# Weight residual split in the first pass: blocks 2 to 23 moved from GpSimd to the Vector engine, with the GpSimd loop shortened and its waits thinned

A Trainium2 kernel in raw Bass, reviewed for correctness before it was run.

## The reference

~~~python
import jax, jax.numpy as jnp
from jax import lax
import numpy as np
D_MODEL = 1024
BATCH = 1
SEQ = 2048
DEPTH = 1
DEC_BATCH = 8
DEC_SEQ = 4
PAST_LEN = 16384
PAGE_SIZE = 128
N_META = 16
W_A = D_MODEL // 2
W_B = D_MODEL - W_A
A_HEADS = 8
A_HEAD_DIM = W_A // A_HEADS
CONV_W = 4
RG_C = 8.0
B_HEADS = 4
B_DK = W_B // B_HEADS
B_DV = W_B // B_HEADS
CHUNK = 64
D_FF = 4 * D_MODEL
IN_COLS = 2 * W_A + 4 * W_B
EPS = 1e-6
F_MIN = 1e-30
kernel_name = "hymba_rglru_hgrn2_decoder_step"
def _rms(x):
    x32 = x.astype(jnp.float32)
    return x32 * lax.rsqrt(jnp.mean(x32 * x32, axis=-1, keepdims=True) + EPS)
def _rmsnorm(x, g):
    return (_rms(x) * g.astype(jnp.float32)).astype(x.dtype)
def _lin_combine(c1, c2):
    a1, b1 = c1
    a2, b2 = c2
    return a1 * a2, a2 * b1 + b2
def _hgrn2_chunk(S, q, k, v, logf):
    C = q.shape[2]
    b = jnp.cumsum(logf, axis=2)
    inter = jnp.einsum('bhck,bhkv->bhcv', q * jnp.exp(b), S)
    diff = b[:, :, :, None, :] - b[:, :, None, :, :]
    mask = jnp.tril(jnp.ones((C, C), dtype=bool))[:, :, None]
    decay = jnp.exp(jnp.where(mask, diff, 0.0)) * mask.astype(diff.dtype)
    A = jnp.einsum('bhtk,bhtsk,bhsk->bhts', q, decay, k)
    intra = jnp.einsum('bhts,bhsv->bhtv', A, v)
    b_last = b[:, :, -1:, :]
    S_new = S * jnp.exp(b_last[:, :, 0, :])[..., None] + jnp.einsum(
        'bhsk,bhsv->bhkv', k * jnp.exp(b_last - b), v)
    return S_new, inter + intra
def _hgrn2(q, k, v, logf, S0, first_len):
    Bn, H, T, _ = q.shape
    S, o_first = _hgrn2_chunk(S0, q[:, :, :first_len], k[:, :, :first_len],
                              v[:, :, :first_len], logf[:, :, :first_len])
    rest = T - first_len
    if rest == 0:
        return o_first, S
    n = rest // CHUNK
    def split(z):
        return jnp.moveaxis(z[:, :, first_len:].reshape(Bn, H, n, CHUNK, z.shape[-1]), 2, 0)
    S, o_rest = lax.scan(lambda s, xs: _hgrn2_chunk(s, *xs), S,
                         (split(q), split(k), split(v), split(logf)))
    o_rest = jnp.moveaxis(o_rest, 0, 2).reshape(Bn, H, rest, v.shape[-1])
    return jnp.concatenate([o_first, o_rest], axis=2), S
def _mixer(hn, conv_buf, h0, S0, w_in, conv_w, conv_b, w_ra, b_ra, w_rx, b_rx,
           lam, lb, gn, w_out, first_len):
    Bn, T, _ = hn.shape
    f32 = jnp.float32
    u = (hn @ w_in).astype(f32)
    xa, ga, qb, fb, ib, gb = jnp.split(
        u, [W_A, 2 * W_A, 2 * W_A + W_B, 2 * W_A + 2 * W_B, 2 * W_A + 3 * W_B], axis=-1)
    xpad = jnp.concatenate([conv_buf.astype(f32), xa], axis=1)
    cw = conv_w.astype(f32)
    xc = conv_b.astype(f32) + sum(xpad[:, j:j + T] * cw[j] for j in range(CONV_W))
    new_conv = xpad[:, T:]
    xh = xc.reshape(Bn, T, A_HEADS, A_HEAD_DIM)
    r = jax.nn.sigmoid(jnp.einsum('bthi,hij->bthj', xh, w_ra.astype(f32)) + b_ra).reshape(Bn, T, W_A)
    ig = jax.nn.sigmoid(jnp.einsum('bthi,hij->bthj', xh, w_rx.astype(f32)) + b_rx).reshape(Bn, T, W_A)
    log_a = -RG_C * r * jax.nn.softplus(-lam.astype(f32))
    a = jnp.exp(log_a)
    bt = jnp.sqrt(-jnp.expm1(2.0 * log_a)) * ig * xc
    bt = bt.at[:, 0].add(a[:, 0] * h0.astype(f32))
    _, hs = lax.associative_scan(_lin_combine, (a, bt), axis=1)
    y_a = hs * jax.nn.gelu(ga)
    h_new = hs[:, -1]
    def heads(z):
        return z.reshape(Bn, T, B_HEADS, -1).transpose(0, 2, 1, 3)
    q = heads(jax.nn.silu(qb)) * (B_DK ** -0.5)
    lbh = lb.astype(f32).reshape(B_HEADS, 1, B_DK)
    fpre = heads(fb)
    f = lbh + (1.0 - lbh) * jax.nn.sigmoid(fpre)
    logf = jnp.log(jnp.maximum(f, F_MIN))
    k = (1.0 - lbh) * jax.nn.sigmoid(-fpre)
    v = heads(ib)
    o, S_new = _hgrn2(q, k, v, logf, S0.astype(f32), first_len)
    o = o.transpose(0, 2, 1, 3)
    o = _rms(o) * gn.astype(f32) * jax.nn.silu(gb.reshape(Bn, T, B_HEADS, B_DV))
    y = jnp.concatenate([y_a, o.reshape(Bn, T, W_B)], axis=-1)
    return (y.astype(hn.dtype) @ w_out), new_conv, h_new, S_new
def setup_inputs(seed: int = 0) -> dict:
    key = jax.random.key(seed)
    ks = jax.random.split(key, 24)
    nrm = jax.random.normal
    f32 = jnp.float32
    u_a = jax.random.uniform(ks[13], (DEPTH, W_A), f32, 0.9, 0.999)
    return {
        "x_prompt": nrm(ks[0], (BATCH, SEQ, D_MODEL), f32),
        "x_sample": nrm(ks[1], (DEC_BATCH, DEC_SEQ, D_MODEL), f32),
        "state_rglru_h": 0.5 * nrm(ks[2], (DEPTH, DEC_BATCH, W_A), f32),
        "state_rglru_conv": nrm(ks[3], (DEPTH, DEC_BATCH, CONV_W - 1, W_A), f32),
        "state_hgrn2": 0.3 * nrm(ks[4], (DEPTH, DEC_BATCH, B_HEADS, B_DK, B_DV), f32),
        "meta_tokens": nrm(ks[5], (N_META, D_MODEL), f32),
        "ln_mix": 1.0 + 0.02 * nrm(ks[6], (DEPTH, D_MODEL), f32),
        "w_in": nrm(ks[7], (DEPTH, D_MODEL, IN_COLS), f32) * D_MODEL ** -0.5,
        "conv_w": nrm(ks[8], (DEPTH, CONV_W, W_A), f32) * CONV_W ** -0.5,
        "conv_b": 0.02 * nrm(ks[9], (DEPTH, W_A), f32),
        "w_rg_a": nrm(ks[10], (DEPTH, A_HEADS, A_HEAD_DIM, A_HEAD_DIM), f32) * A_HEAD_DIM ** -0.5,
        "b_rg_a": 0.02 * nrm(ks[11], (DEPTH, A_HEADS, A_HEAD_DIM), f32),
        "w_rg_x": nrm(ks[12], (DEPTH, A_HEADS, A_HEAD_DIM, A_HEAD_DIM), f32) * A_HEAD_DIM ** -0.5,
        "b_rg_x": 0.02 * nrm(ks[14], (DEPTH, A_HEADS, A_HEAD_DIM), f32),
        "rg_lambda": jnp.log(u_a / (1.0 - u_a)),
        "hgrn_lb": 0.5 * nrm(ks[15], (DEPTH, W_B), f32),
        "hgrn_norm": 1.0 + 0.02 * nrm(ks[16], (DEPTH, B_DV), f32),
        "w_out": nrm(ks[17], (DEPTH, D_MODEL, D_MODEL), f32) * D_MODEL ** -0.5,
        "ln_mlp": 1.0 + 0.02 * nrm(ks[18], (DEPTH, D_MODEL), f32),
        "w_up": nrm(ks[19], (DEPTH, D_MODEL, D_FF), f32) * D_MODEL ** -0.5,
        "w_down": nrm(ks[20], (DEPTH, D_FF, D_MODEL), f32) * D_FF ** -0.5,
        "ln_final": 1.0 + 0.02 * nrm(ks[21], (D_MODEL,), f32),
    }
def reference(x_prompt, x_sample, state_rglru_h, state_rglru_conv, state_hgrn2,
              meta_tokens, ln_mix, w_in, conv_w, conv_b, w_rg_a, b_rg_a, w_rg_x, b_rg_x,
              rg_lambda, hgrn_lb, hgrn_norm, w_out, ln_mlp, w_up, w_down, ln_final):
    f32 = jnp.float32
    lbs = jax.nn.softmax(hgrn_lb.astype(f32), axis=0)
    lb_all = jnp.clip(jnp.cumsum(lbs, axis=0) - lbs[0], 0.0, 1.0)
    meta = jnp.broadcast_to(meta_tokens.astype(x_prompt.dtype), (BATCH, N_META, D_MODEL))
    xp = jnp.concatenate([meta, x_prompt], axis=1)
    xs = x_sample
    p_conv = jnp.zeros((BATCH, CONV_W - 1, W_A), f32)
    p_h = jnp.zeros((BATCH, W_A), f32)
    p_S = jnp.zeros((BATCH, B_HEADS, B_DK, B_DV), f32)
    ph_l, pc_l, pS_l, sh_l, sc_l, sS_l = [], [], [], [], [], []
    for l in range(DEPTH):
        wl = (w_in[l], conv_w[l], conv_b[l], w_rg_a[l], b_rg_a[l], w_rg_x[l], b_rg_x[l],
              rg_lambda[l], lb_all[l], hgrn_norm[l], w_out[l])
        mp, cp, hp, Sp = _mixer(_rmsnorm(xp, ln_mix[l]), p_conv, p_h, p_S, *wl, N_META)
        ms, cs, hs, Ss = _mixer(_rmsnorm(xs, ln_mix[l]), state_rglru_conv[l], state_rglru_h[l],
                                state_hgrn2[l], *wl, xs.shape[1])
        xp = xp + mp
        xs = xs + ms
        pn = _rmsnorm(xp, ln_mlp[l])
        xp = xp + jnp.square(jax.nn.relu(pn @ w_up[l])) @ w_down[l]
        sn = _rmsnorm(xs, ln_mlp[l])
        xs = xs + jnp.square(jax.nn.relu(sn @ w_up[l])) @ w_down[l]
        ph_l.append(hp); pc_l.append(cp); pS_l.append(Sp)
        sh_l.append(hs); sc_l.append(cs); sS_l.append(Ss)
    y_prompt = _rmsnorm(xp, ln_final)[:, N_META:]
    y_sample = _rmsnorm(xs, ln_final)
    return (y_prompt, y_sample, jnp.stack(ph_l), jnp.stack(pc_l), jnp.stack(pS_l),
            jnp.stack(sh_l), jnp.stack(sc_l), jnp.stack(sS_l))
_drawn_inputs = setup_inputs
def setup_inputs(seed=0):
    import zlib
    import numpy as np
    out = dict(_drawn_inputs(seed))
    spreads = {}
    factors = {'meta_tokens': 4.618,
     'b_rg_a': 8.0,
     'b_rg_x': 8.0,
     'hgrn_norm': 6.452,
     'ln_mlp': 3.385,
     'ln_final': 2.757}
    for name, (base, spread) in spreads.items():
        noise = np.random.default_rng([zlib.crc32(name.encode()), seed]).standard_normal(out[name].shape)
        drawn = base * np.exp(spread * noise) if base else spread * noise
        out[name] = __import__('jax').numpy.asarray(drawn.astype(out[name].dtype))
    for name, factor in factors.items():
        out[name] = (out[name] * factor).astype(out[name].dtype)
    return out
~~~

## The kernel before

This version passed the check below.

Parts that the change does not touch are left out, as marked.

~~~python
from contextlib import ExitStack
import numpy as np
import concourse.bass as bass
from concourse import mybir
F32 = mybir.dt.float32
F32R = mybir.dt.float32r
I32 = mybir.dt.int32
ALU = mybir.AluOpType
ACT = mybir.ActivationFunctionType
P = 128
DM = 1024
KB = DM // P
META, SEQ = 16, 2048
NSEQ, SLEN = 8, 4
NSMP = NSEQ * SLEN
HEADS = 4
CH = 128
LEVELS = 7
TAPS = 4
FF_GROUPS = 4
EPS = 1e-6
F_MIN = 1e-30
QSCALE = float(P) ** -0.5
TH = [1024, META + SEQ - 1024 + NSMP]
NP = [1024, META + SEQ - 1024]
TAIL = NP[1] - 1024
T8 = TAIL + NSMP
TMAX = TH[1]
TILES = [[(0, 512), (512, 512)], [(0, 358), (358, 358), (716, 356)]]
NT = [2, 3]
NCH = 8
BLOCKS = 96
V, G, XA, F, Q = range(5)
GA0, OUT0, MLP0 = 20, 24, 32
OUT_ORDER = [0, 1, 2, 4, 5, 6, 7, 3]
PC = {}
# ... lines 37 to 41 left out
NPARAM = _at
def unit_no(p, blk, t):
    return p * BLOCKS * NT[0] + blk * NT[p] + t
def tile_no(p, t, b):
    return KB * (NT[0] * p + t) + b + 1
# ... lines 47 to 53 left out
RG_STEPS = [
# ... lines 55 to 60 left out
S_STEPS = [["s0", "s1", "s2", "s3", "s5", "s6", "s7"],
# ... lines 62 to 64 left out
O_STEPS = 4
PREP_STEPS = 25
PIECES = ["VT", "D"] + [f"L{l}" for l in range(1, 8)] + ["KT", "U", "O", "SS", "S1", "S2", "S3"]
SLOTS = [dict(zip(range(16), PIECES)),
         dict(zip([0, 4, 5, 6, 8, 9, 10, 12, 13, 14, 15, 16, 18, 19, 21, 22], PIECES))]
GATE_SLOT = [16, 24]
SQUARES_AFTER = {1: [0], 2: [1], 3: [2], 4: [3], 5: [4, 5], 6: [6, 7]}
RS_SLOT = [7, 1]
FINAL_SLOTS = {3: ("NF", 0), 4: ("FN", 0), 5: ("FN", 1), **{8 + b: ("FY", b) for b in range(8)}}
def schedule(p):
    out = []
    for i in range(HEADS + 1):
        blks = [5 * i + b for b in range(5)] if i < HEADS else [GA0 + c for c in range(4)]
        s = 0
        for blk in blks:
            for t in range(NT[p]):
                for half in range(2):
                    pieces = []
                    if p and i == 0 and s in FINAL_SLOTS:
                        pieces.append(FINAL_SLOTS[s])
                    if i == 0 and s == RS_SLOT[p]:
                        pieces.append(("RS", 0))
                    if i >= 1 and s in SLOTS[p]:
                        pieces.append((SLOTS[p][s], i - 1))
                    if i < HEADS and s == GATE_SLOT[p]:
                        pieces.append(("GATE", i))
                    out.append((i, blk, t, half, pieces))
                    s += 1
    return out
def aux_uses(p, name):
# ... lines 95 to 100 left out
    if name[0] == "L":
        return 1 + (p == 1 and int(name[1]) <= 4)
    if name == "U":
        return 2 + 3 * p
# ... lines 105 to 117 left out
AUX = number_aux()
def build(nc, ins, outs):
    (xT, wall, par_d, wra_d, wrx_d, h0_d, cs_d, ss_d, ident_d, mask_d, smask_d) = ins
    (y_d, hp_d, cp_d, sp_d, hs_d, csn_d, ssn_d) = outs
    kept_hi = nc.dram_tensor("kept_hi", [BLOCKS, P, DM], F32, kind="Internal").ap()
    kept_lo = nc.dram_tensor("kept_lo", [BLOCKS, P, DM], F32, kind="Internal").ap()
    with ExitStack() as ctx:
        def sb(name, shape, dt=F32, stack=ctx):
            return stack.enter_context(nc.sbuf_tensor(name, shape, dt))
        def sem(name):
            return ctx.enter_context(nc.semaphore(name))
        a_hi = sb("a_hi", [P, KB, TMAX], F32R)
        a_lo = sb("a_lo", [P, KB, TMAX], F32R)
        xy = sb("xy", [P, KB, TMAX])
        w_st = sb("w_st", [P, 2, DM])
        w_hi = sb("w_hi", [P, 2, DM], F32R)
        w_lo = sb("w_lo", [P, 2, DM], F32R)
        rs = sb("rs", [P, TMAX])
        tmp = sb("tmp", [P, 2, 512])
# ... lines 137 to 146 left out
        w_rx = sb("w_rx", [P, 4, P])
        with ExitStack() as r:
            q = sb("q", [P, TMAX], stack=r)
            k = sb("k", [P, TMAX], stack=r)
            f = sb("f", [P, TMAX], stack=r)
            v = sb("v", [P, TMAX], stack=r)
            gate = sb("gate", [P, 2, TMAX], stack=r)
            with ExitStack() as r2:
                xs = sb("xs", [P, KB, TMAX], stack=r2)
            v_tok = sb("v_tok", [P, 9, P], stack=r)
# ... lines 157 to 177 left out
        bank = [ctx.enter_context(nc.psum_tensor(f"bank{j}", [P, 512], F32)) for j in range(4)]
        aux = [ctx.enter_context(nc.psum_tensor(f"aux{j}", [P, 512], F32)) for j in range(4)]
        w_in = [sem("w_in0"), sem("w_in1")]
        w_split = sem("w_split")
        w_ready = sem("w_ready")
        w_kept = [sem("w_kept0"), sem("w_kept1")]
        w_again = [sem("w_again0"), sem("w_again1")]
        unit_done = sem("unit_done")
        bank_free = [sem(f"bank_free{j}") for j in range(4)]
        aux_done = sem("aux_done")
# ... lines 188 to 204 left out
        post_half = sem("post_half")
        zeroed = sem("zeroed")
        spread = sem("spread")
        level = sem("level")
        s_step = sem("s_step")
        s_load = sem("s_load")
        s_store = sem("s_store")
        rg_step = sem("rg_step")
        rg_act = sem("rg_act")
        o_inv = sem("o_inv")
        y_hi = sem("y_hi")
        y_ready = sem("y_ready")
        b_act = sem("b_act")
        b_lo_ready = sem("b_lo_ready")
        b_sum = sem("b_sum")
        h_sq = sem("h_sq")
        h_ready = sem("h_ready")
        f_sq = sem("f_sq")
        f_sum = sem("f_sum")
        y_out = sem("y_out")
        stored = sem("stored")
        small_out = sem("small_out")
        def evacuated(eng, u):
            eng.wait_ge(bank_free[u % 4], u // 4 + 1)
        def filled(eng, a):
            eng.wait_ge(aux_done, a + 1)
        def drained(eng, a):
            eng.wait_ge(aux_free[a % 4], a // 4 + 1)
        def col(name, j=0):
            return par[:, PC[name] + j:PC[name] + j + 1]
        def norms_before(p, which):
            return 2 * NT[0] * p + which * NT[p]
        def chunk_sets(p):
            return [(0, 4), (4, 4)] + ([(8, 1)] if p else [])
        def span(c, n=1):
            return (CH * c, CH * c + (CH * n if c < NCH else T8))
        def rows(c):
            return CH if c < NCH else T8
        block = ctx.enter_context(nc.Block())
        @block.sync
        def _(sync):
            def load(m, slot):
                sync.dma_start(w_st[:, slot, :], wall[m]).then_inc(w_in[slot], 16)
            def keep(m, slot):
                sync.dma_start(kept_hi[m], w_hi[:, slot, :].bitcast(F32)).then_inc(w_kept[slot], 16)
                sync.dma_start(kept_lo[m], w_lo[:, slot, :].bitcast(F32)).then_inc(w_kept[slot], 16)
            for j in range(2):
                load(j, j)
            with sync.Fori(0, BLOCKS // 2 - 1) as i:
                for j in range(2):
                    sync.wait_ge(w_ready, 2 * i + (j + 1))
                    load(2 * i + (2 + j), j)
                    keep(2 * i + j, j)
            for j in range(2):
                sync.wait_ge(w_ready, BLOCKS - 1 + j)
                keep(BLOCKS - 2 + j, j)
        @block.gpsimd
        def _(pool):
            pool.memset(ones[:, :], 1.0).then_inc(consts, 1)
            pool.memset(eps[:, :], EPS).then_inc(consts, 1)
            pool.memset(hprev[:, :], 0.0).then_inc(consts, 1)
            pool.memset(xhist[:, :, :], 0.0).then_inc(consts, 1)
            pool.memset(state[:, :, :], 0.0).then_inc(consts, 1)
            def split(slot, n):
                pool.wait_ge(w_split, n + 1)
                pool.tensor_tensor(w_lo[:, slot, :], w_st[:, slot, :], w_hi[:, slot, :].bitcast(F32),
                                   ALU.subtract).then_inc(w_ready, 1)
            pool.wait_ge(consts, 1)
            for j in range(2):
                split(j, j)
            with pool.Fori(1, BLOCKS // 2) as i:
                for j in range(2):
                    pool.wait_ge(w_kept[j], 32 * i)
                    pool.wait_ge(unit_done, 2 * NT[0] * i + unit_no(0, j - 1, 0))
                    split(j, 2 * i + j)
            def reload(m, slot):
                pool.dma_start(w_hi[:, slot, :], kept_hi[m]).then_inc(w_again[slot], 16)
                pool.dma_start(w_lo[:, slot, :], kept_lo[m]).then_inc(w_again[slot], 16)
            for j in range(2):
                pool.wait_ge(w_kept[j], 32 * (BLOCKS // 2))
                pool.wait_ge(unit_done, unit_no(0, BLOCKS + j - 1, 0))
                reload(j, j)
            with pool.Fori(1, BLOCKS // 2) as i:
                for j in range(2):
                    pool.wait_ge(unit_done, 2 * NT[1] * i + unit_no(1, j - 1, 0))
                    reload(2 * i + j, j)
        @block.tensor
        def _(pe):
            def weights(p, blk):
                if p:
                    pe.wait_ge(w_again[blk % 2], 32 * (blk // 2 + 1))
                else:
                    pe.wait_ge(w_ready, blk + 1)
            def half_unit(u, slot, hi, lo, c0, n, korder, half, ready=None, first=0):
                ps = bank[u % 4][:, 0:n]
                for j in range(4 * half, 4 * half + 4):
                    if ready is not None:
                        pe.wait_ge(ready, first + j)
                    kb = korder[j]
                    wh, wl = (w[:, slot, kb * P:(kb + 1) * P] for w in (w_hi, w_lo))
                    xh, xl = hi[:, kb, c0:c0 + n], lo[:, kb, c0:c0 + n]
                    pe.matmul(ps, wh, xh, start=(j == 0), stop=False)
                    pe.matmul(ps, wh, xl, start=False, stop=False)
                    mm = pe.matmul(ps, wl, xh, start=False, stop=(j == 7))
                if half:
                    mm.then_inc(unit_done, 1)
            def open_bank(a):
                if a >= 4:
                    drained(pe, a - 4)
                return aux[a % 4]
            def ones_sum(a, src, c0, n):
                pe.matmul(open_bank(a)[:, 0:n], ones[:, :], src[:, c0:c0 + n], start=True,
                          stop=True).then_inc(aux_done, 1)
            def final_sums(p):
                pe.wait_ge(f_sum, KB * sum(NT[:p + 1]))
                for t, (c0, w) in enumerate(TILES[p]):
                    ones_sum(AUX[(p, "NF", 0)] + t, rf, c0, w)
            def piece(p, name, i):
                a = AUX.get((p, name, i))
                n = 4 * p + i
                if name == "RS":
                    pe.wait_ge(consts, 5)
                    pe.wait_ge(const_in, 16 * 3)
                    pe.wait_ge(x_acc, KB * (p + 1))
                    for t, (c0, w) in enumerate(TILES[p]):
                        ones_sum(a + t, rs, c0, w)
                elif name == "NF":
                    final_sums(0)
                elif name == "VT":
                    for t in range(NT[p]):
                        evacuated(pe, unit_no(p, 5 * i + V, t))
                    for s, (c, m) in enumerate(chunk_sets(p)):
                        ps = open_bank(a + s)
                        for j in range(m):
                            lo_, hi_ = span(c + j)
                            mm = pe.transpose(ps[0:rows(c), j * P:(j + 1) * P], v[:, lo_:hi_], ident[:, :])
                        mm.then_inc(aux_done, 1)
                elif name == "D":
                    for t in range(NT[p]):
                        pe.wait_ge(post, post_no(p, 2, i, t) + 1)
                    for s, (c, m) in enumerate(chunk_sets(p)):
                        ps = open_bank(a + s)
                        for j in range(m):
                            lo_, hi_ = span(c + j)
# ... lines 349 to 351 left out
                elif name[0] == "L":
# ... lines 353 to 360 left out
                    mm.then_inc(aux_done, 1)
                    if p and lv <= 4:
                        w = T8 if lv <= 2 else TAIL
                        q8 = q[:, CH * NCH:CH * NCH + w].rearrange("p (n h x) -> p n h x", h=2, x=x)
# ... lines 365 to 430 left out
            for p in range(2):
                nt = NT[p]
                for it, blk, t, half, pieces in schedule(p):
                    u = unit_no(p, blk, t)
                    c0, w = TILES[p][t]
                    if half == 0:
                        if t == 0:
                            weights(p, blk)
                        open_unit(u)
                    half_unit(u, blk % 2, a_hi, a_lo, c0, w, natural, half, x_ready if blk == 0 else None,
                              tile_no(p, t, 0))
                    for name, i in pieces:
                        if name not in ("FN", "FY", "S1", "S2", "S3"):
                            piece(p, name, i)
                for m in range(KB):
                    blk = OUT0 + m
                    weights(p, blk)
                    for t, (c0, w) in enumerate(TILES[p]):
                        u = unit_no(p, blk, t)
                        open_unit(u)
                        for half in range(2):
                            half_unit(u, blk % 2, a_hi, a_lo, c0, w, OUT_ORDER, half, y_ready if m == 0 else None,
                                      tile_no(p, t, 0))
                pe.wait_ge(b_sum, (KB - 1) * sum(NT[:p + 1]))
# ... lines 455 to 457 left out
                hb = p * 8 * NT[0] * FF_GROUPS
                with pe.Fori(0, FF_GROUPS) as g:
                    for stage in range(2):
                        with pe.Fori(0, 2) as qd:
                            for j in range(4):
                                blk = MLP0 + 8 * stage + j
                                if p:
                                    pe.wait_ge(w_again[j % 2], 256 * g + 64 * qd + 32 * (blk // 2 + 1))
                                else:
                                    pe.wait_ge(w_ready, 16 * g + 4 * qd + (blk + 1))
                                for t, (c0, w) in enumerate(TILES[p]):
                                    lu = j * nt + t
                                    pe.wait_ge(bank_free[lu % 4], 4 * nt * g + nt * qd
                                               + (unit_no(p, MLP0 + 8 * stage, 0) // 4 + lu // 4))
                                    if stage and j == 0:
                                        pe.wait_ge(h_ready, 8 * nt * g + (hb + 7 * nt + t + 1))
                                    hi, lo = (a_hi, a_lo) if stage else (b_hi, b_lo)
                                    for half in range(2):
                                        half_unit(lu, j % 2, hi, lo, c0, w, natural, half)
            final_sums(1)
        @block.scalar
        def _(act):
# ... lines 480 to 482 left out
            def round_weights(n):
                act.wait_ge(w_in[n % 2], 16 * (n // 2 + 1))
                if n >= 2:
                    act.wait_ge(w_kept[n % 2], 32 * (n // 2))
                    act.wait_ge(unit_done, unit_no(0, n - 1, 0))
                fn(w_hi[:, n % 2, :], w_st[:, n % 2, :], ACT.Copy).then_inc(w_split, 1)
            def round_weights_mlp(g, stage, qd, j):
                n0 = MLP0 + 8 * stage + j
                act.wait_ge(w_in[j % 2], 128 * g + 32 * qd + 16 * (n0 // 2 + 1))
                act.wait_ge(w_kept[j % 2], 256 * g + 64 * qd + 32 * (n0 // 2))
                act.wait_ge(unit_done, 16 * NT[0] * g + 4 * NT[0] * qd + unit_no(0, n0 - 1, 0))
                fn(w_hi[:, j % 2, :], w_st[:, j % 2, :], ACT.Copy).then_inc(w_split, 1)
            def load_x(p, dst, b):
                x0 = TH[0] * p
# ... lines 497 to 530 left out
            def piece(p, name, i):
# ... lines 532 to 541 left out
                elif name in ("VT", "KT"):
                    dst = v_tok if name == "VT" else k_tok
                    if name == "VT" and i > 0:
                        filled(act, AUX[(p, "O", i - 1)] + 1 + p)
                    if name == "KT" and i > 0:
                        filled(act, AUX[(p, "U", i - 1)] + aux_uses(p, "U") - 1)
                    if name == "KT":
# ... lines 549 to 554 left out
                elif name == "O":
                    filled(act, a + len(chunk_sets(p)) - 1)
                    if p and i == 0:
                        act.wait_ge(stored, 16 * KB)
                    for s, (c, m) in enumerate(chunk_sets(p)):
# ... lines 560 to 562 left out
                        fn(q[:, lo_:hi_], ps, ACT.Square).then_inc(aux_free[(a + s) % 4], 1)
                    if p and i + 1 < HEADS:
                        act.wait_ge(s_step, s_at(p, i, "smul"))
                        load_state(i + 1)
# ... lines 567 to 596 left out
            def unit_fn(p, it, blk, t):
                u = unit_no(p, blk, t)
                c0, w = TILES[p][t]
                kind = blk - 5 * it if it < HEADS else None
                if kind in (G, Q):
# ... lines 602 to 605 left out
                    elif kind == Q:
                        act.wait_ge(post, post_no(p, 0, it, NT[p] - 1) + 1)
                        if p and it > 0:
                            act.wait_ge(s_store, 16 * it)
                    elif it > 0:
# ... lines 611 to 630 left out
            for p in range(2):
                th = TH[p]
                for t, (c0, w) in enumerate(TILES[p]):
                    for b in range(KB):
                        if t == 0 or p == 0:
                            act.wait_ge((x_in2 if t else x_in)[b], 16 * (1 if t else 2 * p + 1))
                        if p and b == 0 and t == 0:
                            act.wait_ge(unit_done, unit_no(1, 0, 0))
                        fn(a_hi[:, b, c0:c0 + w], xs[:, b, c0:c0 + w], ACT.Copy,
                           scale=col("ln_mix", b)).then_inc(x_hi, 1)
# ... lines 641 to 648 left out
                started = False
                for it, blk, t, half, pieces in schedule(p):
                    if p == 0 and blk and t == 0 and half == 0:
                        round_weights(blk + 1)
                    if ("RS", 0) in pieces:
                        piece(p, "RS", 0)
                        started = True
                    if half:
                        queue.append((it, blk, t))
                    while started and queue:
                        unit_fn(p, *queue.pop(0))
                    for name, i in pieces:
                        if name not in ("RS", "FN", "S1", "S2", "S3"):
                            piece(p, name, i)
                if p:
                    act.wait_ge(rg_step, rg_at(1, 3, "ncs"))
                    act.dma_start(hs_d, hout[:, :, :]).then_inc(small_out, 16)
                    act.dma_start(csn_d, ncs[:, :, :, :]).then_inc(small_out, 16)
                act.wait_ge(unit_done, unit_no(p, OUT0, 0))
                if p == 0:
                    round_weights(OUT0 + 1)
                for t, (c0, w) in enumerate(TILES[p]):
                    for n, b in enumerate(OUT_ORDER):
# ... lines 672 to 682 left out
                for m in range(KB):
                    if m and p == 0:
                        round_weights(OUT0 + m + 1)
                    for t, (c0, w) in enumerate(TILES[p]):
                        u = unit_no(p, OUT0 + m, t)
                        bu = KB * NT[0] * p + m * NT[p] + t
                        evacuated(act, u)
# ... lines 690 to 698 left out
                nt = NT[p]
                ub = unit_no(p, MLP0, 0) // 4
                def squared_relu(g, qd):
                    for j in range(4):
                        if p == 0:
                            round_weights_mlp(g, 0, qd, j + 1)
                        for t, (c0, w) in enumerate(TILES[p]):
# ... lines 706 to 709 left out
                            fn(z, z, ACT.Square).then_inc(h_sq, 1)
                with act.Fori(0, FF_GROUPS - 1) as g:
                    with act.Fori(0, 2) as qd:
                        squared_relu(g, qd)
                    if p == 0:
                        with act.Fori(0, 2) as qd:
                            for j in range(4):
                                round_weights_mlp(g, 1, qd, j + 1)
                for qd in range(2):
                    squared_relu(FF_GROUPS - 1, qd)
                if p == 0:
                    act.wait_ge(unit_done, unit_no(0, BLOCKS - KB, 0))
                    for b in range(KB):
                        load_x(1, xs, b)
                act.wait_ge(h_ready, 8 * FF_GROUPS * sum(NT[:p + 1]))
                for m in range(KB):
                    if p == 0 and m + 1 < KB:
                        round_weights(BLOCKS - KB + m + 1)
                    for t, (c0, w) in enumerate(TILES[p]):
                        evacuated(act, unit_no(p, BLOCKS - KB + m, t))
                        if m * nt + t >= 2:
                            act.wait_ge(f_sum, final_no(p, m, t) - 2)
# ... lines 732 to 749 left out
        def _(dve):
# ... lines 751 to 789 left out
            def place(p, lv, a):
# ... lines 791 to 802 left out
                parts = [(a, P, 0, CH * NCH, NCH)]
                if p and lv <= 4:
                    w = T8 if lv <= 2 else TAIL
                    parts.append((a + 1, w, CH * NCH, CH * NCH + w, 1))
# ... lines 807 to 813 left out
            def piece(p, name, i):
# ... lines 815 to 830 left out
                elif name[0] == "L":
# ... lines 832 to 834 left out
                    merge(p, n, lv).then_inc(level, 1)
                elif name == "KT" and p:
                    drained(dve, AUX[(p, "VT", i)] + 2)
                    if i > 0:
# ... lines 839 to 844 left out
                elif name == "U":
# ... lines 846 to 850 left out
                    for c in range(last):
                        u = a + c // 4
                        filled(dve, u)
                        if c % 4 == 0 and c:
                            drained(dve, u - 1)
                        else:
# ... lines 857 to 886 left out
                elif name == "GATE":
                    dve.wait_ge(rg_act, 2 * n + 1)
                    T, E, I = ta[:, 0:th], ea[:, 0:th], ig[:, 0:th]
                    rg(p, i, "u", stt(E, E, 1.0, T, ALU.add, ALU.mult))
                    rg(p, i, "a", ts(T, E, -1.0, 1.0, ALU.mult, ALU.add))
                    rg(p, i, "v", stt(E, E, 2.0, E, ALU.subtract, ALU.mult))
                    for t in range(NT[p]):
                        drained(dve, a + 2 * t + 1)
# ... lines 895 to 902 left out
                    y = xy[:, HEADS + i, :]
                    if p and i == 0:
                        dve.wait_ge(stored, 16 * KB)
                    rg(p, i, "scan", dve.tensor_tensor_scan(y[:, 0:th], T, I, hprev[:, i:i + 1], ALU.mult, ALU.add))
# ... lines 907 to 911 left out
            def read_out(p, it, blk, t):
                u = unit_no(p, blk, t)
                c0, w = TILES[p][t]
                kind = blk - 5 * it if it < HEADS else None
                ps = bank[u % 4]
                if kind == V and it > 0:
                    filled(dve, AUX[(p, "VT", it - 1)] + 1 + p)
                if kind == Q and it > 0:
                    filled(dve, AUX[(p, "SS", it - 1)] + 1 + p)
                if p and kind == G and it == 1:
                    dve.wait_ge(y_out, KB)
                if kind is None and blk > GA0:
                    dve.wait_ge(post, post_no(p, 3, blk - GA0 - 1, t) + 1)
                dve.wait_ge(unit_done, u + 1)
                if kind == XA and c0 + w > NP[p]:
                    n = NP[p] - c0
                    tt(xpad[:, TAPS - 1 + c0:TAPS - 1 + NP[p]], ps[:, 0:n], rs[:, c0:c0 + n], ALU.mult)
# ... lines 929 to 935 left out
            def finish_unit(p, it, blk, t):
# ... lines 937 to 948 left out
                elif kind == F:
                    fc, kc = f[:, c0:c0 + w], k[:, c0:c0 + w]
                    if p == 0 and it == 0 and t == 0:
                        dve.wait_ge(prep, PREP_STEPS)
                    ts(fc, fc, lbv[:, 1, it:it + 1], lbv[:, 0, it:it + 1], ALU.mult, ALU.add).then_inc(post_half, 1)
                    ts(kc, kc, lbv[:, 1, it:it + 1], None, ALU.mult)
                    dve.wait_ge(post_half, (p * 4 * NT[0]) + it * NT[p] + t + 1)
                    ts(fc, fc, F_MIN, None, ALU.max).then_inc(post, 1)
                else:
                    c = blk - GA0
                    y = xy[:, HEADS + c, c0:c0 + w]
                    tt(y, y, ge[:, c0:c0 + w], ALU.mult).then_inc(post, 1)
            def convolve(p, i):
                for t in range(NT[p]):
                    evacuated(dve, unit_no(p, 5 * i + XA, t))
                rg(p, i, "hist", dve.tensor_copy(xpad[:, 0:TAPS - 1], xhist[:, i, :]))
                def taps(out, src, names):
                    for j, name in enumerate(names):
                        wj = col("conv_w", 4 * i + j)
                        if j == 0:
                            rg(p, i, name, ts(out, src(0), wj, col("conv_b", i), ALU.mult, ALU.add))
                        else:
                            rg(p, i, name, stt(out, src(j), wj, out, ALU.mult, ALU.add))
                taps(xc[:, 0:NP[p]], lambda j: xpad[:, j:j + NP[p]], ["c0", "c1", "c2", "c3"])
                if p:
                    taps(xc[:, NP[1]:TH[1]].rearrange("p (b s) -> p b s", s=SLEN),
                         lambda j: spad[:, i, :, j:j + SLEN], ["sc0", "sc1", "sc2", "sc3"])
            lam = par[:, PC["lam"]:PC["lam"] + 4]
            lb_in = par[:, PC["lb"]:PC["lb"] + 4]
            dve.wait_ge(par_in, 16)
            prep_step(ts(sp[:, 1, :], lam, -1.0, None, ALU.mult))
            prep_step(tt(sp[:, 0, :], sp[:, 1, :], lam, ALU.max))
            prep_step(tt(lbv[:, 0, :], lb_in, lb_in, ALU.subtract))
            def rest_of_prep():
                dve.wait_ge(prep_act, 2)
                prep_step(dve.reciprocal(lbv[:, 1, :], lbv[:, 0, :]))
                prep_step(tt(lbv[:, 0, :], lbv[:, 0, :], lbv[:, 1, :], ALU.mult))
                prep_step(tt(lbv[:, 0, :], lbv[:, 0, :], lbv[:, 0, :], ALU.subtract))
                prep_step(ts(lbv[:, 0, :], lbv[:, 0, :], 0.0, 1.0, ALU.max, ALU.min))
                prep_step(ts(lbv[:, 1, :], lbv[:, 0, :], -1.0, 1.0, ALU.mult, ALU.add))
                prep_step(ts(sp[:, 2, :], sp[:, 0, :], 2.0, None, ALU.add))
                prep_step(dve.reciprocal(sp[:, 2, :], sp[:, 2, :]))
                prep_step(tt(sp[:, 0, :], sp[:, 0, :], sp[:, 2, :], ALU.mult))
                prep_step(tt(sp[:, 2, :], sp[:, 0, :], sp[:, 0, :], ALU.mult))
                prep_step(ts(sp[:, 3, :], sp[:, 2, :], 1.0 / 17, None, ALU.mult))
                for d in (15, 13, 11, 9, 7, 5, 3):
                    prep_step(stt(sp[:, 3, :], sp[:, 3, :], 1.0 / d, sp[:, 2, :], ALU.add, ALU.mult))
                prep_step(stt(sp[:, 3, :], sp[:, 3, :], 1.0, sp[:, 0, :], ALU.add, ALU.mult))
                prep_step(ts(sp[:, 3, :], sp[:, 3, :], 2.0, None, ALU.mult))
                prep_step(stt(sp[:, 1, :], sp[:, 1, :], 0.0, sp[:, 3, :], ALU.max, ALU.add))
                prep_step(ts(sp[:, 2, :], sp[:, 1, :], 4.0, None, ALU.mult))
                prep_step(ts(sp[:, 3, :], sp[:, 1, :], -8.0, None, ALU.mult))
                assert count["prep"] == PREP_STEPS
            for p in range(2):
                th, nt = TH[p], NT[p]
                for t, (c0, w) in enumerate(TILES[p]):
                    for b in range(KB):
                        dve.wait_ge(x_hi, tile_no(p, t, b))
                        stt(a_lo[:, b, c0:c0 + w], xs[:, b, c0:c0 + w], col("ln_mix", b),
                            a_hi[:, b, c0:c0 + w].bitcast(F32), ALU.mult, ALU.subtract).then_inc(x_ready, 1)
                if p == 0:
                    for b in range(KB):
                        add_input_square(0, b)
                    rest_of_prep()
                dve.wait_ge(x_ready, tile_no(p, NT[p] - 1, KB - 1))
                dve.memset(attn[:, :], 0.0).then_inc(zeroed, 1)
                dve.wait_ge(zeroed, p + 1)
                dve.wait_ge(smp_in, 16 * (1 + 4 * p))
                dve.wait_ge(consts, 5)
                pending = []
                queue = []
                started = False
                for it, blk, t, half, pieces in schedule(p):
                    names = [n_ for n_, _ in pieces]
                    if "RS" in names:
                        piece(p, "RS", 0)
                        started = True
                    if half:
                        queue.append((it, blk, t))
                    while started and queue:
                        un = queue.pop(0)
                        read_out(p, *un)
                        if un[1] == 5 * un[0] + XA and un[0] < HEADS and un[2] == nt - 1:
                            convolve(p, un[0])
                        pending.append(un)
                        if len(pending) > 1:
                            finish_unit(p, *pending.pop(0))
                    last_of_iteration = half and t == nt - 1 and blk in (5 * it + Q, GA0 + 3)
                    if last_of_iteration:
                        while pending:
                            finish_unit(p, *pending.pop(0))
                    for name, i in pieces:
                        if name not in ("RS", "NF"):
                            piece(p, name, i)
                for t, (c0, w) in enumerate(TILES[p]):
                    for n, b in enumerate(OUT_ORDER):
                        dve.wait_ge(y_hi, tile_no(p, t, n))
                        tt(a_lo[:, b, c0:c0 + w], xy[:, b, c0:c0 + w], a_hi[:, b, c0:c0 + w].bitcast(F32),
                           ALU.subtract).then_inc(y_ready, 1)
                for m in range(KB):
                    dve.wait_ge(x_in[m], 16 * (2 * p + 2))
                    for t, (c0, w) in enumerate(TILES[p]):
                        u = unit_no(p, OUT0 + m, t)
                        bu = KB * NT[0] * p + m * nt + t
                        x = xy[:, m, c0:c0 + w]
                        dve.wait_ge(unit_done, u + 1)
                        tt(x, x, bank[u % 4][:, 0:w], ALU.add).then_inc(bank_free[u % 4], 1)
                        dve.wait_ge(b_act, bu + 1)
                        stt(b_lo[:, m, c0:c0 + w], x, col("ln_mlp", m), b_hi[:, m, c0:c0 + w].bitcast(F32),
                            ALU.mult, ALU.subtract).then_inc(b_lo_ready, 1)
                        if m:
                            if m > 1:
                                dve.wait_ge(b_sum, sum_no(p, m - 1, t))
                            r_ = rs[:, c0:c0 + w]
                            tt(r_, r_, tmp[:, bu % 2, 0:w], ALU.add).then_inc(b_sum, 1)
                invert(p, 1, AUX[(p, "N2", 0)])
                ub = unit_no(p, MLP0, 0)
                hb = p * 8 * NT[0] * FF_GROUPS
                def hidden(g, qd):
                    for j in range(4):
                        for t, (c0, w) in enumerate(TILES[p]):
                            lu = j * nt + t
                            dve.wait_ge(unit_done, 16 * nt * g + 4 * nt * qd + (ub + lu + 1))
                            z = tmp[:, lu % 2, 0:w]
                            stt(z, bank[lu % 4][:, 0:w], 0.0, rs[:, c0:c0 + w], ALU.max,
                                ALU.mult).then_inc(bank_free[lu % 4], 1)
                            dve.wait_ge(h_sq, 8 * nt * g + 4 * nt * qd + (hb + lu + 1))
                            tt(a_lo[:, 4 * qd + j, c0:c0 + w], z, a_hi[:, 4 * qd + j, c0:c0 + w].bitcast(F32),
                               ALU.subtract).then_inc(h_ready, 1)
                def add_residual(g, qd, j, t):
                    c0, w = TILES[p][t]
                    lu = j * nt + t
                    dve.wait_ge(unit_done, 16 * nt * g + 4 * nt * qd + (ub + 8 * nt + lu + 1))
                    x = xy[:, 4 * qd + j, c0:c0 + w]
                    tt(x, x, bank[lu % 4][:, 0:w], ALU.add).then_inc(bank_free[lu % 4], 1)
                with dve.Fori(0, FF_GROUPS - 1) as g:
                    with dve.Fori(0, 2) as qd:
                        hidden(g, qd)
                    with dve.Fori(0, 2) as qd:
                        for j in range(4):
                            for t in range(nt):
                                add_residual(g, qd, j, t)
                for qd in range(2):
                    hidden(FF_GROUPS - 1, qd)
# ... lines 1093 to 1112 left out
def _weight_blocks(w_in, w_out, w_up, w_down):
    def blk(w, r0, c0):
        return w[r0:r0 + DM, c0:c0 + P].reshape(KB, P, P).transpose(1, 0, 2).reshape(P, DM)
    half = DM // 2
    xa0, ga0, q0, f0, v0, g0 = (half * j for j in range(6))
    out = []
    for i in range(HEADS):
        out += [blk(w_in, 0, c + P * i) for c in (v0, g0, xa0, f0, q0)]
    out += [blk(w_in, 0, ga0 + P * c) for c in range(4)]
    w_o = np.concatenate([w_out[half:], w_out[:half]], axis=0)
    out += [blk(w_o, 0, P * m) for m in range(KB)]
    for g in range(FF_GROUPS):
# ... lines 1125 to 1136 left out
def kernel(x_prompt, x_sample, state_rglru_h, state_rglru_conv, state_hgrn2, meta_tokens, ln_mix, w_in, conv_w,
           conv_b, w_rg_a, b_rg_a, w_rg_x, b_rg_x, rg_lambda, hgrn_lb, hgrn_norm, w_out, ln_mlp, w_up, w_down,
           ln_final):
    import concourse.bacc as bacc
    from concourse.bass_utils import run_bass_kernel_spmd
    A = np.asarray
# ... lines 1143 to 1175 left out
    ins = [nc.dram_tensor(f"in_{n}", a.shape, mybir.dt.from_np(a.dtype), kind="ExternalInput").ap()
           for n, a in arrays.items()]
    outputs = [nc.dram_tensor(f"out_{n}", s, F32, kind="ExternalOutput").ap() for n, s in outs.items()]
# ... lines 1179 to 1191 left out
~~~

## The change

In the first pass each weight block is stored as a rounded high part and a low residual, and GpSimd computed every residual. The change gives the residuals of blocks 2 to 23 (the input projections) to the Vector engine, which issues each one a block ahead inside its schedule loop. GpSimd keeps blocks 0 and 1, waits until all 24 early blocks are ready, and then does blocks 24 to 95. Its direct waits on `w_kept` and `unit_done` are dropped because the Scalar engine makes the same waits before it increments `w_split`.

~~~diff
--- before.py
+++ after.py
@@ -271,12 +271,11 @@
                                    ALU.subtract).then_inc(w_ready, 1)
             pool.wait_ge(consts, 1)
             for j in range(2):
                 split(j, j)
-            with pool.Fori(1, BLOCKS // 2) as i:
+            pool.wait_ge(w_ready, OUT0)
+            with pool.Fori(OUT0 // 2, BLOCKS // 2) as i:
                 for j in range(2):
-                    pool.wait_ge(w_kept[j], 32 * i)
-                    pool.wait_ge(unit_done, 2 * NT[0] * i + unit_no(0, j - 1, 0))
                     split(j, 2 * i + j)
             def reload(m, slot):
                 pool.dma_start(w_hi[:, slot, :], kept_hi[m]).then_inc(w_again[slot], 16)
                 pool.dma_start(w_lo[:, slot, :], kept_lo[m]).then_inc(w_again[slot], 16)
@@ -1018,8 +1017,13 @@
                 pending = []
                 queue = []
                 started = False
                 for it, blk, t, half, pieces in schedule(p):
+                    if p == 0 and 0 < blk < OUT0 - 1 and t == 0 and half == 0:
+                        n = blk + 1
+                        dve.wait_ge(w_split, n + 1)
+                        tt(w_lo[:, n % 2, :], w_st[:, n % 2, :], w_hi[:, n % 2, :].bitcast(F32),
+                           ALU.subtract).then_inc(w_ready, 1)
                     names = [n_ for n_, _ in pieces]
                     if "RS" in names:
                         piece(p, "RS", 0)
                         started = True
~~~

## The check

The check is the build for the chip, then a run in the instruction-level simulator with its race detector on. The run must end, and the outputs must be finite and agree with the reference within bounds. The ways it can end:

A. it passes
B. a data race: two accesses to the same memory (SBUF, PSUM or DRAM) that nothing orders, a PSUM bank conflict among them
C. a semaphore race: a wait that different increments can meet, or an increment or clear that is not ordered with a wait and can change what the wait sees
D. deadlock or hang: instructions wait on each other for ever, whether the build finds the cycle, the simulator stops, or the run times out
E. NaN or inf turns up in an output or on the way
F. wrong values: finite, but they differ from the reference by more than the check allows
G. a read of memory that was never written or still holds another tile's data, or an access out of bounds
H. the build refuses the kernel: no space, an operand or instruction that the hardware rules do not allow, or a check of the builder such as low-precision accumulation
I. the chip stops the program with an error

## The review, before the run

**Dropped waits in the Pool loop.** `split(j, 2*i+j)` still waits `w_split >= n+1`. The Scalar engine increments `w_split` only after `act.wait_ge(w_kept[n % 2], 32 * (n // 2))` and `act.wait_ge(unit_done, unit_no(0, n - 1, 0))`. The old Pool wait, `4*i + 2*(j-1)`, equals `unit_no(0, 2i+j-1, 0)`. `round_weights_mlp` gives the same numbers per trip. Overwriting `w_lo` is therefore ordered after the matmuls and the keep DMAs of block n-2, transitively. The Vector split inherits the same order. Safe.

**Coverage.** Pool does 0 and 1. The Vector engine runs for blk 1..22, so n = 2..23. Pool `Fori(12, 48)` does 24..95. That is 2 + 22 + 72 = 96 increments of `w_ready`, each block once. Safe.

**Handover from Vector to Pool.** `pool.wait_ge(w_ready, OUT0)` needs all 24 early increments, so Pool's increment for block 24 follows the Vector engine's for block 23. Safe.

**Handover from Pool to Vector.** `w_ready` now has two producers, and the meaning "value k means blocks 0..k-1 are split" holds only if their increments are ordered. Call Pool's first two P0 and P1, and the Vector engine's first D2.

- D2 waits only for `w_split >= 3`, that is for `round_weights(2)`.
- That call waits `w_in[0] >= 32`. The load of block 2 follows sync's wait for `w_ready >= 1`.
- It waits `w_kept[0] >= 32`. Keep of block 0 follows the same wait, `w_ready >= 1`.
- It waits `unit_done >= unit_no(0, 1, 0) = 2`. These are the two units of block 0, for which PE waited `w_ready >= 1`.
- The Vector engine's earlier waits (`x_hi`, `prep_act`, `x_ready`, `zeroed`, `smp_in`, `consts` among them) do not mention P1. Pool's `consts` increments precede both of its splits.
- With `RS_SLOT[0] = 7`, the Vector engine reads no unit before slot 7, while D2 sits at slot 4. No `unit_done` wait of block 1 comes first.

Nothing orders P1 before D2. The waits for `w_ready >= 2`, in PE's `weights(0, 1)` and in sync's j = 1 step, can be met by {P0, P1} or by {P0, D2}. In the second case PE reads `w_lo` slot 1 before it is written. Sync also loads block 3 over `w_st` slot 1 while Pool may still read it.

In simulated time P1 probably lands far ahead of D2, so values would be right. A detector working on ordering rather than time should still report the ambiguous wait. Before the change one in-order engine made every increment. A `dve.wait_ge(w_ready, 2)` ahead of the first Vector split would close the gap.

**Later Vector splits.** D3 follows D2 in one queue, and its Scalar chain passes through `w_ready >= 2`. The only ambiguity in the sequence comes from P1.

**Deadlock.** D(n), at the start of block n-1, waits for the Scalar engine, which waits for PE to finish block n-2. PE needs banks from block n-4 and pieces from slots already passed in the Vector order. `pending` holds only the last unit, and it is flushed at the end of each iteration. No cycle found, though some Scalar lines are not shown.

**Reuse of `w_st` and `w_hi`.** Load n+2 follows `w_ready >= n+1`. `round_weights(n+2)` waits for block n's units, which follow the split. Apart from the P1 case this is sound.

**Operands and numerics.** The operation, operands and F32R output are the same. Both inputs cover all 128 partitions, and the Trainium skill's VectorE page raises its two-input hazard only for different start quadrants. Results should match GpSimd's fp32 subtraction. No uninitialised read arises in the expected order.

**Least trust:** the first `then_inc(w_ready, 1)` on the Vector engine, unordered with Pool's `split(1, 1)`.

Chances: A 0.21, B 0.06, C 0.65, D 0.04, E 0.01, F 0.01, G 0.01, H 0.01, I 0.00.

Forecast: C.

## The result

The version failed with a semaphore race.

~~~text
SemaphoreRace: DVE (I-8969) increments semaphore 103:w_ready from 2 to 3 and is not ordered after SP (I-12157)'s wait for it >= 2, which can be met by Pool (I-110) (incremented it to 2) and also by this update: on hardware the wait may pass after either.
~~~

## The repair

A later version passed the same check. Against the failing version:

~~~diff
--- before.py
+++ after.py
@@ -1014,18 +1014,19 @@
                 dve.wait_ge(zeroed, p + 1)
                 dve.wait_ge(smp_in, 16 * (1 + 4 * p))
                 dve.wait_ge(consts, 5)
                 pending = []
                 queue = []
                 started = False
                 for it, blk, t, half, pieces in schedule(p):
                     if p == 0 and 0 < blk < OUT0 - 1 and t == 0 and half == 0:
                         n = blk + 1
+                        dve.wait_ge(w_ready, n)
                         dve.wait_ge(w_split, n + 1)
                         tt(w_lo[:, n % 2, :], w_st[:, n % 2, :], w_hi[:, n % 2, :].bitcast(F32),
                            ALU.subtract).then_inc(w_ready, 1)
                     names = [n_ for n_, _ in pieces]
                     if "RS" in names:
                         piece(p, "RS", 0)
                         started = True
                     if half:
                         queue.append((it, blk, t))
~~~

## Why

**The fault.** After the change, `w_ready` has two producers in the early blocks. Pool increments it for blocks 0 and 1 through `split(j, j)`. The Vector engine increments it for blocks 2 to 23 through the new `tt(w_lo[:, n % 2, :], ...).then_inc(w_ready, 1)`. Every reader takes the value k to mean that blocks 0 to k-1 are split. That holds only if Pool's second increment is ordered before the Vector engine's first.

**The three instructions in the message.**
- SP's wait for `>= 2` is `sync.wait_ge(w_ready, 2 * i + (j + 1))` at i = 0, j = 1. No other SP wait on this semaphore asks for 2, since the last two ask for 95 and 96.
- Pool's increment to 2 is `split(1, 1)`.
- The Vector engine's increment from 2 to 3 is its first, at blk = 1, so n = 2.

**Why nothing orders them.** The Vector split at n = 2 has one wait of its own, `w_split >= 3`, so it waits for `round_weights(2)`; the waits the review lists earlier in the Vector engine's order do not name Pool's second split. That call waits for three things.
- `w_in[0] >= 32`: the load of block 2, which SP issues after `w_ready >= 1`.
- `w_kept[0] >= 32`: the two keep DMAs of block 0, also issued after `w_ready >= 1`.
- `unit_done >= unit_no(0, 1, 0)`, which is 2: the two units of block 0, for which PE waited `w_ready >= 1`.

All of these go back to Pool's first increment and none to its second. SP's wait for 2 comes after those DMAs in SP's own order, so the Vector split is not ordered after that wait either. The wait could therefore be met by Pool's two increments, or by Pool's first and the Vector engine's first.

In the run that was stopped, Pool's increment came first: the Vector engine took the count "from 2 to 3". The report is about missing order, not about a wrong order seen.

**The repair.** It adds one line, `dve.wait_ge(w_ready, n)`, before `dve.wait_ge(w_split, n + 1)`. At n = 2 the only increments that can bring the count to 2 before the Vector split are Pool's two. The Vector engine's first increment therefore comes after `split(1, 1)`, and a count of 2 can only mean that blocks 0 and 1 are split. This is a cure, because the missing order now exists.

The new line does not place the Vector increment after SP's wait. The repaired version passed, so ordering it after Pool's increment was enough for the checker.

For n = 3 to 23 the same line waits for a count that the Vector engine's own previous split completes. The review's proposal, a single `dve.wait_ge(w_ready, 2)` before the first split, is the n = 2 case alone. It was not run, so whether the later waits are needed is not settled.

**Lines with no part in it.** The repair leaves Pool's `pool.wait_ge(w_ready, OUT0)`, the start `OUT0 // 2`, and the removal of Pool's waits on `w_kept` and `unit_done` as they were. It passes with them. The handover from the Vector engine to Pool at block 24 was guarded from the start; only the one from Pool to the Vector engine was not.

## On a chip

It could do harm, though only if Pool's `split(1, 1)` fell behind the whole of block 0's matmuls and the rounding of block 2. Then PE could use slot 1 of `w_lo` before it is written, SP could load block 3 over `w_st` slot 1 while Pool still reads it, and the keep of block 1 could store a wrong residual for the second pass. This rests on the code; the Trainium skill's overview page says engines run in parallel and synchronise only through semaphores, and no run above shows the bad order.

## The review in hindsight

The forecast was right, and the cause it named is the one in the message. The deciding step was to treat the two handovers of `w_ready` separately. The one at block 24 had an explicit wait. For the one at block 2, the review followed each wait in `round_weights(2)` back and found that all of them end at `w_ready >= 1`. It also ruled out an accidental order by noting that the Vector engine reads no unit before slot 7 while its first split sits at slot 4.

It named SP's j = 1 wait, which is the one reported, as well as PE's. Its proposed wait has the same effect as the repair at n = 2.

One consequence was left out: `keep(1, 1)`, released by the same SP wait, could copy an unfinished `w_lo` to DRAM, and the second pass would then reload it. This does not affect the forecast.

## What to carry to other kernels

When work that increments a counting semaphore is divided between two engines, check each handover separately: where a wait takes the count to mean that the first k pieces are done, the new producer's first increment must be ordered after the old producer's last. Trace every wait of the new producer back to the counts it rests on; if all of those chains end short of the old producer's last count, a wait for that count can be met by either engine's increment. A wait by the new producer on the shared semaphore, for the count the old one should have reached, closed the gap here.
